# A change to a kernel

A Trainium2 kernel in raw Bass. Each change is traced through the code before it is run; then its result is given, and at the end why.

## The inputs

From the reference program:

~~~python
D_MODEL = 1024
BATCH = 1
SEQ = 512
DEPTH = 4
N_MIXERS = 3
N_MLA_LAYERS = (DEPTH + 2) // 3
N_SWA_LAYERS = (DEPTH + 1) // 3
N_FOX_LAYERS = DEPTH // 3
BLOCK = 128
NEG_INF = -1e30
RMS_EPS = 1e-6
LN_EPS = 1e-5
DEEPNORM_ALPHA = (2 * DEPTH) ** 0.25
DEEPNORM_BETA = (8 * DEPTH) ** -0.25
MLA_HEADS = 16
MLA_NOPE_DIM = 64
MLA_ROPE_DIM = 32
MLA_V_DIM = 64
MLA_Q_RANK = 384
MLA_KV_RANK = 256
ROPE_THETA = 10000.0
MLA_WIDTH = MLA_HEADS * MLA_V_DIM
MLA_IN = MLA_Q_RANK + MLA_KV_RANK + MLA_ROPE_DIM + MLA_WIDTH
SWA_Q_HEADS = 16
SWA_KV_HEADS = 4
SWA_GROUP = SWA_Q_HEADS // SWA_KV_HEADS
SWA_HEAD_DIM = 64
WINDOW = 128
SWA_WIDTH = SWA_Q_HEADS * SWA_HEAD_DIM
SWA_KV_WIDTH = SWA_KV_HEADS * SWA_HEAD_DIM
SWA_IN = 2 * SWA_WIDTH + 2 * SWA_KV_WIDTH
FOX_HEADS = 16
FOX_HEAD_DIM = 64
FOX_WIDTH = FOX_HEADS * FOX_HEAD_DIM
FOX_IN = 4 * FOX_WIDTH + FOX_HEADS
DEPTH_2 = 1
HEAD_DIM = 64
MIX_WIDTH = D_MODEL
GROUP_WIDTH = MIX_WIDTH // 4
CONV_WIDTH = 3
IDX_HEADS = 8
def setup_inputs(seed=0):
    out = dict(first_inputs(seed))
    for name, value in second_inputs(seed + 1).items():
        if name != "x":
            out[name + "_2"] = value
    return out
def setup_inputs(seed=0):
    import zlib
    import numpy as np
    out = dict(_drawn_inputs(seed))
    spreads = {}
    factors = {'mla_q_norm': 8.0, 'mla_kv_norm': 8.0, 'swa_sinks': 7.72, 'g_ple_2': 23.548}
    for name, (base, spread) in spreads.items():
        noise = np.random.default_rng([zlib.crc32(name.encode()), seed]).standard_normal(out[name].shape)
        drawn = base * np.exp(spread * noise) if base else spread * noise
        out[name] = jnp.asarray(drawn.astype(out[name].dtype))
    for name, factor in factors.items():
        out[name] = (out[name] * factor).astype(out[name].dtype)
    return out
~~~

## The kernel

This version passes the check below. Parts that the changes do not touch are left out, as marked.

~~~python
from contextlib import ExitStack
import numpy as np
import concourse.bass as bass
from concourse import mybir
F32 = mybir.dt.float32
F32R = mybir.dt.float32r
I32 = mybir.dt.int32
ALU = mybir.AluOpType
ACT = mybir.ActivationFunctionType
P = 128
S = 512
T = S // P
# ... lines 13 to 19 left out
BIG = 1e32
HD = 64
HEADS = 16
GROUP = 4
ROPE = 32
# ... lines 25 to 41 left out
CAUSAL_KEYS = [128, 256, 384, 512]
# ... lines 43 to 54 left out
def plan_units(w):
# ... lines 56 to 61 left out
    def rows(name, src, n, first=0):
        for k in range(first, first + n):
            units.append((name, 1, D, [(0, 0, D, src[k * P:(k + 1) * P, :])], 0))
    def mla(j):
# ... lines 66 to 74 left out
        def rope(g):
# ... lines 76 to 170 left out
def build(nc, w, consts, out):
    units = plan_units(w)
    ctx = ExitStack()
    with ctx:
        def sb(name, shape, dt=F32):
# ... lines 176 to 190 left out
        ident, ident_r = sb("ident", [P, P]), sb("ident_r", [P, P], F32R)
# ... lines 192 to 212 left out
        banks = ctx.enter_context(nc.psum_tensor("banks", [P, 8, S], F32))
        bank = [banks[:, i, :] for i in range(8)]
# ... lines 215 to 273 left out
        ps_done, ps_free = sem("ps_done"), sem("ps_free")
        pnb, pexp, pinv, pnorm = sem("pnb"), sem("pexp"), sem("pinv"), sem("pnorm")
        pt_done, pt_free = sem("pt_done"), sem("pt_free")
# ... lines 277 to 282 left out
        class Count:
            def __init__(self):
# ... lines 285 to 294 left out
                self.pair = self.sch = self.tch = self.spill = self.back = self.inv = 0
                self.early = False
# ... lines 297 to 302 left out
        for u, unit in enumerate(units):
# ... lines 304 to 314 left out
        class Head:
            def __init__(self, q, k, rows, vb, v, keys, scale, bias, dst, gate=None, sink=None, sel=False, packed=0):
                self.q, self.k, self.rows, self.vb, self.v, self.keys, self.scale = q, k, rows, VV[vb], v, keys, scale
                self.bias, self.dst, self.gate, self.sink, self.sel, self.p0 = bias, dst, gate, sink, sel, packed
                self.window = keys is WINDOW_KEYS
                self.at = [sum(keys[:t]) for t in range(T)]
                self.pn = [256, 256, 256, 128] if self.window else [512, 384, 256, 128]
                self.pt = [0, self.pn[0], self.pn[0] + self.pn[1] + 128, self.pn[0] + self.pn[1]]
            def score(self, b, t):
                return SB[b][:, self.at[t]:self.at[t] + self.keys[t]]
            def tiles(self, j):
                return range(j, min(j + 2, T) if self.window else T)
        class Pair:
            def __init__(self, q, k, vb, va, keys, scale, bias, dst, gate=None, sinks=None, rope=None, aug=None, sel=False):
                self.rope, self.aug, self.sel = rope, aug, sel
                self.q, self.k, self.vb, self.va, self.keys, self.scale = q, k, VV[vb], va, keys, scale
                self.bias, self.dst, self.gate, self.sinks = bias, dst, gate, sinks
                self.window = keys is WINDOW_KEYS
# ... lines 333 to 338 stand in the diff
                    for j in js:
                        self.pt[j] = n
# ... lines 341 to 346 stand in the diff
            def tiles(self, j):
                return range(j, min(j + 2, T) if self.window else T)
            def t_width(self, js):
                return sum(self.pn[j] for j in js)
        def causal(h):
            return lambda t: zmask[:, S - CAUSAL_KEYS[t]:S]
        def mla_pairs():
            return [Pair(3 + i % 2, i % 3, i // 2 % 2, [(i % 2 * 2 + x) * HD for x in range(2)], CAUSAL_KEYS, MLA_SCALE,
                         lambda t, x: zmask[:, S - CAUSAL_KEYS[t]:S], (OTh, OTl, MLA_OUT[i]), gate=i,
                         rope=(QKl if i % 2 else QKh)[:, 5 + i // 2 % 2, :]) for i in range(HEADS // 2)]
# ... lines 357 to 364 left out
        def rel_pairs():
            return [Pair(p, 4 + p, 1 - p // 2, [(p % 2 * 2 + x) * HD for x in range(2)], CAUSAL_KEYS, SCALE,
                         lambda t, x, p=p: G[:, (2 * p + x + 4) % 8, S - CAUSAL_KEYS[t]:S],
                         (OTh, OTl, (6, 7, 4, 5)[p]), sel=p >= 2) for p in range(4)]
        SEL = [None, misc[:, 0:256], misc[:, 256:640], misc[:, 640:1152]]
        WORK = SEL
        SEL_R = [None, OTl[:, 4, 0:256], OTh[:, 4, 0:384], OTh[:, 5, :]]
# ... lines 372 to 395 left out
        def _(pe):
# ... lines 397 to 459 left out
            def early_ln(*names):
                def early(turn):
                    open_half(names[0])
                    open_half(names[1])
                    turn(3)
                    open_half(names[2])
# ... lines 466 to 492 left out
            def value_half(parts, half):
                o = begin()
                for t in (2 * half, 2 * half + 1):
                    ts = slice(t * P, (t + 1) * P)
# ... lines 497 to 510 left out
            def attention(heads, between=None):
                a0 = c.head
                def scores(i):
                    hd, a = heads[i], a0 + i
                    r = slice(0, hd.rows)
                    if a in ready:
                        groups_stored(pe, ready[a])
                    if hd.rows == HD + 2 and i % 2 == 0 and i != 2:
                        pe.wait_ge(aug_in[i % 4 // 2], 16 * (4 * (i // GROUP) + (0 if i % 4 else 8)))
                    for t in (0, 2, 1, 3):
                        if t != 2 and a:
                            pe.wait_ge(s_free, 3 * (a - 1) + S_BANK[t] + 1)
                        ts = slice(t * P, (t + 1) * P)
                        ks = slice((t + 1) * P - hd.keys[t], (t + 1) * P)
                        mm = three(bank[S_BANK[t]][:, S_COL[t]:S_COL[t] + hd.keys[t]],
                                   QKh[r, hd.q, ts], QKl[r, hd.q, ts], QKh[r, hd.k, ks], QKl[r, hd.k, ks], True, True)
                        if t:
                            mm.then_inc(s_done, 1)
                def turn(i):
                    hd, a = heads[i], a0 + i
                    pe.wait_ge(p_done, a + 1)
                    for j in (0, 1, 3, 2):
                        if j != 3 and a:
                            pe.wait_ge(t_free, 3 * (a - 1) + j + 1)
                        for t in hd.tiles(j):
                            col = hd.at[t] + j * P - ((t + 1) * P - hd.keys[t])
                            o = (hd.pn[1] if j == 3 else 0) + (t - j) * P
                            mm = nc.tensor.transpose(bank[PT_BANK[j]][:, o:o + P], SB[a % 2][:, col:col + P], ident[:, :])
                        if j != 1:
                            mm.then_inc(t_done, 1)
                def mix(i):
                    hd, a = heads[i], a0 + i
                    o = begin()
                    if a in ready_v:
                        groups_stored(pe, ready_v[a])
                    pe.wait_ge(t_free, 3 * a + 3)
                    for j in range(T):
                        mm = nc.tensor.matmul(o[0:HD, j * P:j * P + hd.pn[j]], hd.vb[:, j, hd.v:hd.v + HD],
                                              PT[:, hd.pt[j]:hd.pt[j] + hd.pn[j]], start=(j == 0), stop=(j == T - 1),
                                              skip_group_check=True)
                    end(mm)
                scores(0)
                for i in range(len(heads)):
                    if i + 1 < len(heads):
                        scores(i + 1)
                    if between:
                        between(i)
                    turn(i)
                    if i:
# ... lines 560 to 566 stand in the diff
                    if not 0 <= i < n_pairs or ch >= len(pairs[i].s_chunks):
                        return
                    pr = pairs[i]
                    if ch == 0 and a0 + i in ready_q:
                        groups_stored(pe, ready_q[a0 + i])
                    if ch == 0 and a0 + i in ready_rope:
# ... lines 573 to 580 stand in the diff
                    for t in pr.s_chunks[ch]:
                        ts, ks, cols = at(t)
# ... lines 583 to 589 stand in the diff
                    if pr.sel:
                        pe.wait_ge(ident_round, 1)
                        pe.wait_ge(sel_done, max(pr.s_chunks[ch]))
                    for t in pr.s_chunks[ch]:
                        ts, ks, cols = at(t)
                        if pr.aug:
# ... lines 596 to 612 stand in the diff
                def turn(i, x, ch):
                    if i < 0 or ch >= len(pairs[i].t_chunks):
                        return
                    pr, a = pairs[i], a0 + i
# ... lines 617 to 622 stand in the diff
                            col = pr.at[t] + j * P - ((t + 1) * P - pr.keys[t])
                            mm = nc.tensor.transpose(bank[4 + c.tch % 2][:, o:o + P], SBP[a % 2][x][:, col:col + P], ident[:, :])
                            o += P
                    mm.then_inc(pt_done, 1)
                    c.tch += 1
                def mix(i):
                    if i < 0:
                        return
                    pr, a = pairs[i], a0 + i
                    o = begin()
                    if a in ready_pv:
                        groups_stored(pe, ready_pv[a])
                    pe.wait_ge(pt_free, t_first[i] + 2 * len(pr.t_chunks))
                    for j in range(T):
                        for x in range(2):
                            mm = nc.tensor.matmul(o[HD * x:HD * x + HD, j * P:j * P + pr.pn[j]],
                                                  pr.vb[:, j, pr.va[x]:pr.va[x] + HD],
                                                  PTP[x][:, pr.pt[j]:pr.pt[j] + pr.pn[j]], start=(j == 0), stop=(j == T - 1),
                                                  skip_group_check=True)
                    end(mm)
                    mixed_at[a] = c.g
                def step(i, n):
# ... lines 645 to 648 left out
                    elif n == 2:
                        scores(i + 2, 0)
# ... lines 651 to 654 left out
                    elif n == 5:
                        scores(i + 2, 1)
                    elif n == 6:
                        turn(i, 1, 1)
                    elif n == 7:
# ... lines 660 to 665 stand in the diff
                        points = [4]
                        def next_step():
                            if len(todo) >= points[0]:
                                step(i, todo.pop(0))
                            points[0] -= 1
                        ahead(0)
                        step(i, todo.pop(0))
                        step(i, todo.pop(0))
                        woven.append(next_step)
                        ahead(1)
                        ahead(2)
                        woven.pop()
                    for n in todo:
                        step(i, n)
                    fill(i, 1)
                    fill(i, 2)
                    scores(i + 2, 2)
                    mix(i)
                    fill(i, 3)
                c.pair += n_pairs
            def half_step(k, t, half, src, part, first, last):
                ah, al = src(k, slice(t * P, (t + 1) * P))
                hs = slice(half * S, (half + 1) * S)
                return three(bank[2 * t + half][:, :], ah, al, part[0][:, 0, hs], part[1][:, 0, hs], first, last)
# ... lines 690 to 698 left out
            def out_ahead(name, src, k, chunk_at=None):
                pe.wait_ge(ps_free, c.sch)
# ... lines 701 to 710 left out
            def out_rows(name, n, src, first=True, last=True, turned=None, turn_at=None, chunk_at=None, early=None):
# ... lines 712 to 715 left out
                for k in range(n - held):
                    ahead = k < len(begun)
# ... lines 718 to 722 left out
                    for t in range(T):
                        if ahead and t < 2:
                            continue
                        if paired and k == 0 and t == 2:
                            pe.wait_ge(pt_free, c.tch)
# ... lines 728 to 758 left out
            def turn_tile(t, src, ready=None):
# ... lines 760 to 764 left out
                for half in range(2):
                    for i in range(4):
                        ch = 4 * half + i
# ... lines 768 to 773 left out
            def mla(j):
# ... lines 775 to 799 left out
                def rope(g):
# ... lines 801 to 809 left out
                def keys(g):
                    kv.append(unit("kv_up"))
                    h, l = kv[-1]
                    for x in range(2):
                        o = begin()
                        for k in range(2):
                            mm = three(o[:, :], h[:, k, x * P:(x + 1) * P], l[:, k, x * P:(x + 1) * P],
                                       OTh[:, 3 + k, :], OTl[:, 3 + k, :], k == 0, k == 1)
                        end(mm)
                    ready_q[c.pair + 2 * g] = c.g
                def vals(g):
                    h, l = kv[-1]
                    for half in range(2):
                        o = begin()
                        for t in (2 * half, 2 * half + 1):
                            ts = slice(t * P, (t + 1) * P)
# ... lines 826 to 899 left out
            def fill(i, pos):
                if pos == 1 and i < 5:
                    pair_tile("q", i + 3)
                elif (pos == 2 and 0 <= i < 7) or (pos == 0 and i == -1):
                    tile("gate")
            pair_attention(swa_pairs(), fill, lambda k: out_ahead("out", of(OTh, OTl), k))
            vf = []
            def value_part(o, t, n):
                ts = slice(t * P, (t + 1) * P)
# ... lines 909 to 973 left out
            def idx_block(n):
                t, h0 = 1 + n // 2, n % 2 * 4
                keys = CAUSAL_KEYS[t]
# ... lines 977 to 983 left out
                for half in range(2):
                    for p, (qp, kp) in enumerate(((QKh, QKh), (QKh, QKl), (QKl, QKh))):
                        for x in range(2):
                            r = slice(HD * x, HD * x + HD)
                            mm = nc.tensor.matmul(bank[2 * half + x][:, 0:keys], qp[r, h0 // 2 + half, qs], kp[r, 4, 0:keys],
# ... lines 989 to 1012 left out
            def fill(i, pos):
                if pos == 0:
                    if i < 1:
                        pair_tile("q", i + 3)
                    elif i == 2:
                        value_half(parts, 1)
                        released()
                        released()
                        ready_pv[c.pair + 2] = c.g
                elif pos == 1:
                    if i < 1:
                        pair_tile("k", i + 3)
                    elif i == 1:
                        parts.extend([unit("v"), unit("v")])
                        value_half(parts, 0)
            def mixed_ahead(k):
                if k == 0:
                    pe.wait_ge(conv_lo, 2)
                out_ahead("out", src, k, chunk_at)
            def src(k, ts):
                return OTh[:, OUT_ORDER[k], ts], OTl[:, OUT_ORDER[k], ts]
# ... lines 1034 to 1040 stand in the diff
                row_step(k, t, of(XTh, XTl), ple[k], k == 0, False)
            def ple_early(turn):
                for k in range(4):
                    ple.append(unit("ple_gate"))
# ... lines 1045 to 1051 left out
            for lo, hi in ((0, KF_A), (KF_A, KF)):
# ... lines 1053 to 1056 left out
                out_rows("down", hi - lo, lambda k, ts: (ff_dst[lo + k][0][:, ff_dst[lo + k][2], ts],
                                                         ff_dst[lo + k][1][:, ff_dst[lo + k][2], ts]),
                         first=lo == 0, last=lo > 0, turned=lambda t: HT[t % 2], turn_at=TURNS["rms"], chunk_at=lambda k: ff_at[lo + k], early=ple_early)
# ... lines 1060 to 1081 left out
            def project(t):
# ... lines 1083 to 1091 left out
                ts = slice(t * P, (t + 1) * P)
# ... lines 1093 to 1112 left out
        def _(sp):
# ... lines 1114 to 1123 left out
            for u in range(NU):
# ... lines 1125 to 1138 left out
                if u == conv0 + 1:
                    sp.wait_ge(rel_dma, 16 * 8)
                    sp.wait_ge(xt_lo, mark["mixed"])
# ... lines 1142 to 1151 left out
        def _(act):
# ... lines 1153 to 1162 left out
            def early():
                split(c.u + LEAD)
                c.early = True
# ... lines 1166 to 1212 left out
            def attention(heads, between=None):
                a0 = c.head
                def exps(i):
                    hd, a = heads[i], a0 + i
                    b = a % 2
                    act.wait_ge(nb_done, a + 1)
                    for t in range(T):
                        sc = hd.score(b, t)
                        ins = nc.scalar.activation(sc, sc, ACT.Exp, bias=nb[:, b, t:t + 1], scale=hd.scale,
                                                   accum_out=rs[:, b, t:t + 1])
                    if hd.sink is not None:
                        ins = nc.scalar.activation(es[:, b, 0:4], nb[:, b, 0:4], ACT.Exp, bias=sink[:, hd.sink:hd.sink + 1])
                    ins.then_inc(exp_done, 1)
                def turned(i):
                    hd, a = heads[i], a0 + i
                    if i:
                        act.wait_ge(grp, c.g + 1)
                    for n, j in enumerate((0, 1, 2)):
                        act.wait_ge(t_done, 3 * a + n + 1)
                        width = hd.pn[j] + (P if j == 1 else 0)
                        nc.scalar.activation(PT[:, hd.pt[j]:hd.pt[j] + width], bank[PT_BANK[j]][:, 0:width], ACT.Copy)\
                            .then_inc(t_free, 1)
                def store(i):
                    hd = heads[i]
                    h, l, ch, r0 = hd.dst
                    o = group()
                    if hd.gate is None:
                        hi(h[r0:r0 + HD, ch, :], o[0:HD, :])
                    else:
                        from_tmp(h[r0:r0 + HD, ch, :], otmp[r0:r0 + HD, :])
                exps(0)
                for i in range(len(heads)):
                    if between:
                        between(i)
                    if i + 1 < len(heads):
                        if not c.early:
                            early()
                        exps(i + 1)
                    turned(i)
                    if i:
# ... lines 1253 to 1259 stand in the diff
                        return
                    pr, a = pairs[i], a0 + i
                    b, n0 = a % 2, 4 * x
                    act.wait_ge(pnb, 2 * a + x + 1)
                    for t in range(T):
                        sc = pr.score(b, x, t)
                        ins = nc.scalar.activation(sc, sc, ACT.Exp, bias=nb[:, b, n0 + t:n0 + t + 1], scale=pr.scale,
                                                   accum_out=rs[:, b, n0 + t:n0 + t + 1])
                    if pr.sinks is not None:
                        ins = nc.scalar.activation(es[:, b, n0:n0 + 4], nb[:, b, n0:n0 + 4], ACT.Exp,
                                                   bias=sink[:, pr.sinks[x]:pr.sinks[x] + 1])
                    ins.then_inc(pexp, 1)
                def norm(i, x):
                    if not 0 <= i < n_pairs or pairs[i].gate is not None:
                        return
                    pr, b = pairs[i], (a0 + i) % 2
                    c.inv += 1
                    act.wait_ge(pinv, c.inv)
                    for t in range(T):
# ... lines 1279 to 1290 stand in the diff
                                                 bank[4 + c.tch % 2][:, 0:width], ACT.Copy).then_inc(pt_free, 1)
                            c.tch += 1
                def store(i):
                    if i < 0:
                        return
                    pr = pairs[i]
                    h, l, ch = pr.dst
                    if pr.gate is None:
                        src = group()[:, :]
                        fill(i, 3)
                        nc.scalar.activation(h[:, ch, :], src, ACT.Copy).then_inc(po_hi, 1)
                    else:
                        c.g += 1
                        at_group[i] = c.g
                        fill(i, 3)
                def gated_high(i):
                    if i not in at_group:
                        return
                    h, l, ch = pairs[i].dst
                    g = at_group[i]
                    act.wait_ge(bank_free[(g - 1) % 2], (g + 1) // 2)
# ... lines 1312 to 1317 stand in the diff
                    fill(i, 0)
                    turned(i)
                    gated_high(i - 1)
                    if i not in exps_first:
                        exps(i + 1, 0)
                    if not c.early and 0 <= i < n_pairs - 1:
                        early()
                    fill(i, 5)
                    if i not in exps_first:
                        exps(i + 1, 1)
                    norm(i + 1, 0)
                    fill(i, 1)
                    norm(i + 1, 1)
# ... lines 1331 to 1333 left out
                    store(i)
                gated_high(n_pairs - 1)
                c.pair += n_pairs
# ... lines 1337 to 1344 left out
            def turned_tile(t, save=False):
                ts = slice(t * P, (t + 1) * P)
                for half in range(2):
                    act.wait_ge(xt_done, c.xt + 1)
                    c.xt += 1
                    nc.scalar.activation(XTh[:, 4 * half:4 * half + 4, ts],
                                         bank[2 * t + half][:, :].rearrange("p (k n) -> p k n", k=4), ACT.Copy)\
# ... lines 1352 to 1439 left out
            def rope_tables(j, n):
                rows = slice(ROPE * n, ROPE * n + ROPE)
                act.dma_start(COS[rows, :], consts["rope"][0:ROPE, :]).then_inc(rope_in[j], 16)
                act.dma_start(SIN[rows, :], consts["rope"][ROPE:2 * ROPE, :]).then_inc(rope_in[j], 16)
            def mla(j):
# ... lines 1445 to 1475 left out
                def rope(g):
# ... lines 1477 to 1481 left out
                def keys(g, x):
                    if x == 0:
                        advance()
                    hi(QKh[:, (2 * g + x) % 3, :], group()[:, :])
# ... lines 1486 to 1488 left out
                def fill(i, pos):
                    if i == -2:
                        if pos == 0:
                            rope(0)
                            query(0)
                            keys(0, 0)
                            keys(0, 1)
                            rotated(0)
                            vals(0)
                            query(1)
                    elif i % 2 and i < 5:
                        g = (i + 3) // 2
# ... lines 1501 to 1514 stand in the diff
                            vals(g)
                    elif pos == 1 and i < 7:
                        advance()
# ... lines 1518 to 1520 left out
                pair_attention(mla_pairs(), fill)
# ... lines 1522 to 1538 left out
            nc.scalar.activation(ident_r[:, :], ident[:, :], ACT.Copy).then_inc(ident_round, 1)
# ... lines 1540 to 1543 left out
            act.dma_start(misc[:, 0:256], consts["window"]).then_inc(win_in, 16)
# ... lines 1545 to 1563 left out
            def fill(i, pos):
                if pos == 1 and i < 5:
                    query_pair(i + 3)
                elif (pos == 2 and 0 <= i < 7) or (pos == 0 and i == -1):
                    advance()
                    gate(i + 1)
                elif pos == 3 and i >= 0:
                    rel_rows(i)
# ... lines 1572 to 1593 left out
            def aug_rows(g):
                rows = QKl if g % 2 else QKh
# ... lines 1596 to 1658 left out
            def idx_block(n):
                keys = CAUSAL_KEYS[1 + n // 2]
                for h in range(4):
# ... lines 1662 to 1666 left out
                    nc.scalar.activation(RELU[h][:, 0:keys], bank[h][:, 0:keys], ACT.Relu).then_inc(idx_r, 1)
# ... lines 1668 to 1709 left out
            def fill(i, pos):
                if pos == 0:
                    if i < 1:
                        pair_tile(i + 3)
                    elif i == 2:
                        values(1)
                elif pos == 1:
                    if i < 1:
                        pair_tile(i + 7)
                    elif i == 1:
                        advance()
# ... lines 1721 to 1727 stand in the diff
            rms_tail(KD, lambda t: x_spill[t])
            for lo, hi_m in ((0, KF_A), (KF_A, KF)):
                for m in range(lo, hi_m):
# ... lines 1731 to 1734 left out
                    h, l, ch = ff_dst[m]
                    from_tmp(h[:, ch, :])
                if lo == 0:
                    advance(hi_m)
                    act.wait_ge(w_mid, mark["y3"])
                    nc.scalar.activation(Y3[:, 0:S], bank[6][:, :], ACT.Copy).then_inc(y3, 1)
# ... lines 1741 to 1745 left out
            for t in range(T):
                act.wait_ge(y_done, c.tile + max(1, 2 * t))
                for half in range(2):
                    ins = nc.scalar.activation(G[:, 2 * t + half, :], bank[2 * t + half][:, :], ACT.Sigmoid)
                ins.then_inc(ple_sg, 1)
        @block.vector
        def _(dve):
# ... lines 1753 to 1757 left out
            def group():
                dve.wait_ge(grp, c.g + 1)
                c.g += 1
                return bank[place.get(c.g - 1, PROJ + (c.g - 1) % 2)]
# ... lines 1762 to 1798 left out
            def attention(heads, between=None):
                a0 = c.head
                def maxima(i):
# ... lines 1802 to 1828 left out
                def norm(i):
                    hd, a = heads[i], a0 + i
                    b = a % 2
                    dve.wait_ge(exp_done, a + 1)
                    if hd.sink is not None:
                        link(nc.vector.tensor_tensor(rs[:, b, 0:4], rs[:, b, 0:4], es[:, b, 0:4], ALU.add))
                    link(nc.vector.reciprocal(ri[:, b, 0:4], rs[:, b, 0:4]))
                    for t in range(T):
                        ins = nc.vector.tensor_scalar(hd.score(b, t), hd.score(b, t), ri[:, b, t:t + 1], None, ALU.mult)
                    ins.then_inc(p_done, 1)
                outs = {}
                def gated(i):
                    hd = heads[i]
                    o = outs[i] = (group(), c.g)
                    rows = slice(hd.dst[3], hd.dst[3] + HD)
                    if hd.gate is not None:
                        groups_stored(dve, c.g - 1)
                        nc.vector.scalar_tensor_tensor(otmp[rows, :], o[0][0:HD, :], 0.5, G[rows, hd.gate, :],
                                                       ALU.mult, ALU.mult)\
                            .then_inc(g_tmp, 1)
                def rest(i):
                    hd = heads[i]
                    h, l, ch, r0 = hd.dst
                    o, g = outs[i]
                    rows = slice(r0, r0 + HD)
                    src = o[0:HD, :] if hd.gate is None else otmp[rows, :]
                    lo(l[rows, ch, :], src, h[rows, ch, :]).then_inc(bank_free[(g - 1) % 2], 1)
                maxima(0)
                for i in range(len(heads)):
                    norm(i)
# ... lines 1859 to 1862 left out
                    if i + 1 < len(heads):
                        maxima(i + 1)
                    if i:
                        gated(i - 1)
                rest(len(heads) - 2)
                gated(len(heads) - 1)
# ... lines 1869 to 1875 stand in the diff
                    if not 0 <= i < n_pairs or ch >= len(pairs[i].s_chunks):
                        return
                    pr, a = pairs[i], a0 + i
                    b = a % 2
                    if ch == 0 and pr.window:
# ... lines 1881 to 1884 left out
                        link(ins)
                    dve.wait_ge(ps_done, c.sch + 1)
                    for x in range(2):
# ... lines 1888 to 1894 stand in the diff
                    c.sch += 1
                    if ch < len(pr.s_chunks) - 1:
                        return
                    dve.wait_ge(ps_free, c.sch)
# ... lines 1899 to 1906 left out
                def norm(i, x):
                    if not 0 <= i < n_pairs:
                        return
                    pr, a = pairs[i], a0 + i
                    b, ns = a % 2, slice(4 * x, 4 * x + 4)
                    dve.wait_ge(pexp, 2 * a + x + 1)
                    if pr.sinks is not None:
                        link(nc.vector.tensor_tensor(rs[:, b, ns], rs[:, b, ns], es[:, b, ns], ALU.add))
                    if pr.gate is None:
                        nc.vector.reciprocal(ri[:, b, ns], rs[:, b, ns]).then_inc(pinv, 1)
                        return
                    link(nc.vector.reciprocal(ri[:, b, ns], rs[:, b, ns]))
                    for t in range(T):
                        ins = nc.vector.tensor_scalar(pr.score(b, x, t), pr.score(b, x, t), ri[:, b, 4 * x + t:4 * x + t + 1],
                                                      None, ALU.mult, ALU.add, accum_out=unused[:, t:t + 1])
                    ins.then_inc(pnorm, 1)
                def mixed(i):
                    if i < 0:
                        return
                    pr, a = pairs[i], a0 + i
                    h, l, ch = pr.dst
# ... lines 1928 to 1938 left out
                def low_part(i, src):
                    h, l, ch = pairs[i].dst
                    dve.wait_ge(po_hi, a0 + i + 1)
                    return nc.vector.tensor_tensor(l[:, ch, :], src, h[:, ch, :].bitcast(F32), ALU.subtract)
                def gated_low(i):
# ... lines 1944 to 1949 stand in the diff
                    gated_low(i - 1)
                    fill(i, 4)
                    norm(i + 1, 0)
                    if i in norm_first:
                        norm(i + 1, 1)
                    fill(i, 1)
                    if i not in norm_last and i not in norm_first:
                        norm(i + 1, 1)
                    fill(i, 2)
                    maxima(i + 2, 2)
                    if i < 0:
                        fill(i, 3)
                    mixed(i)
                    if i in norm_last:
                        norm(i + 1, 1)
                    fill(i, 6)
                gated_low(n_pairs - 1)
                c.tch += 2 * len(pairs[0].t_chunks) * n_pairs
                c.pair += n_pairs
            def low(t):
                ts = slice(t * P, (t + 1) * P)
                for half in range(2):
                    dve.wait_ge(xt_hi, c.xt + 1)
                    c.xt += 1
                    ks = slice(4 * half, 4 * half + 4)
                    nc.vector.tensor_tensor(XTl[:, ks, ts], bank[2 * t + half][:, :].rearrange("p (k n) -> p k n", k=4),
                                            XTh[:, ks, ts].bitcast(F32), ALU.subtract).then_inc(xt_lo, 1)
# ... lines 1977 to 1984 left out
            def ln_tail(i):
# ... lines 1986 to 2010 left out
                def norm(n):
                    if n == 0:
                        dve.wait_ge(gain_in, 16)
                    h_norm(n, ROWS[n], V[:, :, :].rearrange("p a b -> p (a b)"))
# ... lines 2015 to 2057 left out
            def mla(j):
# ... lines 2059 to 2100 left out
                def rope(g):
# ... lines 2102 to 2111 left out
                def low_rope(g, p):
                    rows = (QKl if p else QKh)[:, 5 + g % 2, :]
                    dve.wait_ge(g_hi, hi_rope[g] + p)
                    for x in range(2):
                        r = HD * x + ROPE * p
                        o = HD * x + ROPE * (1 - p)
                        ins = nc.vector.tensor_tensor(rows[o:o + ROPE, :], RA[r:r + ROPE, :], rows[r:r + ROPE, :].bitcast(F32), ALU.subtract)
                    ins.then_inc(rope_done, 1)
                def keys(g, x):
                    o = group()
                    stored(lo(QKl[:, (2 * g + x) % 3, :], o[:, :], QKh[:, (2 * g + x) % 3, :]))
                def fill(i, pos):
                    if i == -2:
                        if pos == 0:
                            rope(0)
                            query(0)
                            rope_sum()
                            keys(0, 0)
                            keys(0, 1)
# ... lines 2131 to 2135 left out
                            if j:
                                dve.wait_ge(x_out, 16 * T * 3)
                    elif i % 2 and i < 5:
                        g = (i + 3) // 2
# ... lines 2140 to 2155 stand in the diff
                            low_rope(g, 0)
                            c.g += 2
                        elif pos == 6:
                            low_rope(g, 1)
# ... lines 2160 to 2165 left out
                pair_attention(mla_pairs(), fill, norm_last=(1, 3))
# ... lines 2167 to 2188 left out
            def fill(i, pos):
                if pos == 0 and i == -2:
                    dve.wait_ge(x_out, 16 * T)
                elif pos == 1 and i < 5:
                    query_pair(i + 3)
                elif (pos == 2 and 0 <= i < 7) or (pos == 0 and i == -1):
                    gate(i + 1)
                    gate_at[i + 1] = c.g
            pair_attention(swa_pairs(), fill, norm_first=(-1,))
            ln_tail(1)
            for rows in (QKh, QKl):
                for slot in (6, 7):
                    nc.vector.memset(rows[:, slot, :].bitcast(F32), 1.0).then_inc(fx_m, 1)
# ... lines 2202 to 2273 left out
            def top(n):
                for _ in range(min(n, len(rounds))):
# ... lines 2276 to 2278 left out
                    if t not in rounds:
                        nc.vector.tensor_scalar(SEL_R[t], WORK[t], TAKEN / 2, NEG, ALU.is_gt, ALU.mult).then_inc(sel_done, 1)
# ... lines 2281 to 2326 left out
            def fill(i, pos):
# ... lines 2328 to 2334 left out
                elif pos == 1:
                    if i < 0:
                        top(2)
                    if i < 1:
                        pair_tile(i + 7)
                    elif i == 1:
# ... lines 2341 to 2347 stand in the diff
                    c.g += 1
                    o = group()
                    groups_stored(dve, c.g - 1)
                    h, l, ch = ff_dst[m]
                    nc.vector.tensor_tensor(otmp[:, :], o[:, :], SG[m % 2], ALU.mult).then_inc(g_tmp, 1)
                    stored(lo(l[:, ch, :], otmp[:, :], h[:, ch, :]))
                if lo_m == 0:
                    dve.wait_ge(w_mid, mark["y3"])
                    nc.vector.tensor_copy(Y3[:, S:2 * S], bank[7][:, :]).then_inc(y3, 1)
# ... lines 2357 to 2361 left out
            for t in range(T - 1):
# ... lines 2363 to 2366 left out
                for half in range(2):
                    hs = slice(half * S, half * S + S)
                    ins = nc.vector.tensor_tensor(YT[:, hs], bank[2 * t + half][:, :], G[:, 2 * t + half, :], ALU.mult)
# ... lines 2370 to 2374 left out
            for n, (lo, hi) in enumerate(LAST_PIECES):
                dve.wait_ge(y_done, c.tile + 2 * T + n)
                link(nc.vector.tensor_tensor(YT[:, lo:hi], bank[LAST_BANKS[n]][:, 0:hi - lo],
# ... lines 2378 to 2465 left out
def tables():
# ... lines 2467 to 2475 left out
    rope = np.concatenate([cos, cos, -sin, sin])
    dist = q + P - np.arange(2 * P)[None, :]
    window = np.where((dist >= 0) & (dist < P), dist, BIG).astype(f)
# ... lines 2479 to 2490 left out
def kernel(**inputs):
    cols = {n: np.asarray(inputs[n]) for n in ("mla_q_norm", "mla_kv_norm", "fox_b_f", "pool_scale_2", "rel_bias_2", "conv_w_2")}
# ... lines 2493 to 2512 left out
~~~

## The check

Each version is built for the chip and then run in the instruction-level simulator with its race detector on. The run must end, and the outputs must be finite and agree with the reference within bounds. A version can fail by a data race, a semaphore race, a deadlock, NaN or inf, wrong values, a read of memory that it has not written, or a refusal by the build. The simulator fills memory that was never written with NaN and refuses most reads of bytes that still belong to an earlier tile.

## Change 1, to the kernel above

~~~diff
--- before.py
+++ after.py
@@ -333,6 +333,7 @@
                 self.at = [sum(keys[:t]) for t in range(T)]
                 self.pn = [256, 256, 256, 128] if self.window else [512, 384, 256, 128]
                 self.s_chunks = [(0, 1), (2, 3)] if self.window else [(2, 0), (1,), (3,)] if sel else [(2, 0), (3,), (1,)]
+                self.apart = not self.window and not sel
                 self.t_chunks = [(0, 1), (2, 3)] if self.window else [(0,), (1, 3), (2,)]
                 self.pt, n = {}, 0
                 for js in self.t_chunks:
@@ -341,6 +342,8 @@
                         n += self.pn[j]
             def score(self, b, x, t):
                 return SBP[b][x][:, self.at[t]:self.at[t] + self.keys[t]]
+            def s_bank(self, ch, n):
+                return 2 * ch if self.apart else 2 * (n % 2)
             def s_col(self, t):
                 ts = next(ts for ts in self.s_chunks if t in ts)
                 return sum(self.keys[u] for u in ts[:ts.index(t)])
@@ -560,7 +563,7 @@
                         mix(i - 1)
                 mix(len(heads) - 1)
                 c.head += len(heads)
-            def pair_attention(pairs, fill, ahead):
+            def pair_attention(pairs, fill, ahead, spread=True):
                 a0, n_pairs = c.pair, len(pairs)
                 t_first = [c.tch + 2 * len(pairs[0].t_chunks) * i for i in range(n_pairs)]
                 def scores(i, ch):
@@ -573,8 +576,14 @@
                         pe.wait_ge(rope_done, ready_rope[a0 + i])
                     if ch == 0 and pr.aug and i % 2 == 0:
                         pe.wait_ge(aug_in[pr.aug[2]], 16 * 4)
-                    if c.sch >= 2:
+                    if pr.apart and ch == 2:
+                        if c.tch:
+                            pe.wait_ge(pt_free, c.tch)
+                    elif pr.apart and ch == 1 and c.sch >= 3:
+                        pe.wait_ge(ps_free, c.sch - 2)
+                    elif c.sch >= 2:
                         pe.wait_ge(ps_free, c.sch - 1)
+                    b0 = pr.s_bank(ch, c.sch)
                     def at(t):
                         return (slice(t * P, (t + 1) * P), slice((t + 1) * P - pr.keys[t], (t + 1) * P),
                                 slice(pr.s_col(t), pr.s_col(t) + pr.keys[t]))
@@ -583,7 +592,7 @@
                         for n, (qp, kp) in enumerate(((QKh, QKh), (QKh, QKl), (QKl, QKh))):
                             for x in range(2):
                                 r = slice(HD * x, HD * x + HD)
-                                mm = nc.tensor.matmul(bank[2 * (c.sch % 2) + x][:, cols], qp[r, pr.q, ts], kp[r, pr.k, ks],
+                                mm = nc.tensor.matmul(bank[b0 + x][:, cols], qp[r, pr.q, ts], kp[r, pr.k, ks],
                                                       start=n == 0 and t == pr.s_chunks[ch][0],
                                                       stop=n == 2 and pr.rope is None and not pr.aug and not (pr.sel and t),
                                                       skip_group_check=True)
@@ -596,17 +605,17 @@
                             rows, r0, _ = pr.aug
                             for x in range(2):
                                 r = slice(HD * x + r0, HD * x + r0 + 4)
-                                mm = nc.tensor.matmul(bank[2 * (c.sch % 2) + x][:, cols], rows[r, 6, ts], rows[r, 7, ks],
+                                mm = nc.tensor.matmul(bank[b0 + x][:, cols], rows[r, 6, ts], rows[r, 7, ks],
                                                       start=False, stop=True, skip_group_check=True)
                         if pr.sel and t:
                             for x in range(2):
-                                mm = nc.tensor.matmul(bank[2 * (c.sch % 2) + x][:, cols], ident_r[:, :], SEL_R[t],
+                                mm = nc.tensor.matmul(bank[b0 + x][:, cols], ident_r[:, :], SEL_R[t],
                                                       start=False, stop=True, skip_group_check=True)
                         if pr.rope is not None:
                             for n, kp in enumerate((QKh, QKl)):
                                 for x in range(2):
                                     r = slice(HD * x, HD * x + HD)
-                                    mm = nc.tensor.matmul(bank[2 * (c.sch % 2) + x][:, cols], pr.rope[r, ts], kp[r, 7, ks],
+                                    mm = nc.tensor.matmul(bank[b0 + x][:, cols], pr.rope[r, ts], kp[r, 7, ks],
                                                           start=False, stop=n == 1, skip_group_check=True)
                     mm.then_inc(ps_done, 1)
                     c.sch += 1
@@ -617,6 +626,8 @@
                     pe.wait_ge(pnorm, 2 * a + x + 1)
                     if c.tch >= 2:
                         pe.wait_ge(pt_free, c.tch - 1)
+                    if pr.apart and x == 0 and ch == 0:
+                        pe.wait_ge(ps_free, c.sch)
                     o = 0
                     for j in pr.t_chunks[ch]:
                         for t in pr.tiles(j):
@@ -660,6 +671,23 @@
                         turn(i, 1, 2)
                 for i in range(-2, n_pairs):
                     fill(i, 0)
+                    if spread and 0 <= i < n_pairs - 1:
+                        step(i, 0)
+                        step(i, 1)
+                        fill(i, 1)
+                        step(i, 3)
+                        step(i, 4)
+                        if pairs[i].window:
+                            step(i, 6)
+                        fill(i, 2)
+                        if not pairs[i].window:
+                            step(i, 6)
+                            step(i, 7)
+                        for ch in range(3):
+                            scores(i + 2, ch)
+                        mix(i)
+                        fill(i, 3)
+                        continue
                     todo = [0, 1, 4, 2, 3, 6, 5, 7] if pairs[0].window and i == 0 else list(range(8))
                     if i == n_pairs - 1:
                         todo = [n for n, ch in ((0, 0), (1, 1), (3, 2), (4, 0), (6, 1), (7, 2)) if ch < len(pairs[i].t_chunks)]
@@ -1034,7 +1062,7 @@
             def chunk_at(k):
                 return at_mixed if k < 4 else mixed_at[c.pair - 8 + k]
             pe.wait_ge(idx_r, 24)
-            pair_attention(rel_pairs(), fill, mixed_ahead)
+            pair_attention(rel_pairs(), fill, mixed_ahead, spread=False)
             out_rows("out", KD, src, turned=lambda t: HT[t % 2], turn_at=TURNS["rms"], chunk_at=chunk_at, early=early_ff)
             ple = []
             def ple_step(k, t):
@@ -1253,7 +1281,7 @@
                         store(i - 1)
                 store(len(heads) - 1)
                 c.head += len(heads)
-            def pair_attention(pairs, fill, exps_first=()):
+            def pair_attention(pairs, fill, exps_first=(), spread=True):
                 a0, n_pairs = c.pair, len(pairs)
                 def exps(i, x):
                     if not 0 <= i < n_pairs:
@@ -1279,12 +1307,14 @@
                         sc = pr.score(b, x, t)
                         ins = nc.scalar.activation(sc, sc, ACT.Copy, scale=ri[:, b, 4 * x + t:4 * x + t + 1])
                     ins.then_inc(pnorm, 1)
-                def turned(i):
+                def turned(i, *only):
                     if i < 0:
                         return
                     pr = pairs[i]
                     for x in range(2):
-                        for js in pr.t_chunks:
+                        for ch, js in enumerate(pr.t_chunks):
+                            if only and (x, ch) not in only:
+                                continue
                             act.wait_ge(pt_done, c.tch + 1)
                             width = pr.t_width(js)
                             nc.scalar.activation(PTP[x][:, pr.pt[js[0]]:pr.pt[js[0]] + width],
@@ -1312,6 +1342,25 @@
                     nc.scalar.activation(h[:, ch, :], otmp[:, :], ACT.Copy).then_inc(po_hi, 1)
                 at_group = {}
                 for i in range(-2, n_pairs):
+                    if spread and 0 <= i < n_pairs - 1:
+                        fill(i, 0)
+                        turned(i, (0, 0), (0, 1))
+                        gated_high(i - 1)
+                        exps(i + 1, 0)
+                        if not c.early:
+                            early()
+                        fill(i, 5)
+                        fill(i, 1)
+                        if pairs[i].window:
+                            turned(i, (1, 0), (1, 1))
+                        else:
+                            turned(i, (0, 2), (1, 0))
+                        exps(i + 1, 1)
+                        fill(i, 2)
+                        if not pairs[i].window:
+                            turned(i, (1, 1), (1, 2))
+                        store(i)
+                        continue
                     if i in exps_first:
                         exps(i + 1, 0)
                         exps(i + 1, 1)
@@ -1501,14 +1550,12 @@
                         if pos == 5:
                             rope(g)
                             query(i + 3)
-                            if i > 0:
-                                keys(g, 0)
                         elif pos == 1:
                             if i < 0:
                                 advance()
                                 gate(2)
-                                keys(g, 0)
                         elif pos == 2:
+                            keys(g, 0)
                             keys(g, 1)
                             rotated(g)
                         elif pos == 3:
@@ -1721,7 +1768,7 @@
                         values(0)
                 elif pos == 5 and i == 2:
                     advance()
-            pair_attention(rel_pairs(), fill, (2,))
+            pair_attention(rel_pairs(), fill, (2,), spread=False)
             groups_stored(act, c.g)
             reload(lambda t: x_spill[t], ROWS[0])
             vectors(4, w["g_mix_post_2"][0], w["g_ffn_pre_2"][0])
@@ -1869,7 +1916,7 @@
                 rest(len(heads) - 1)
                 c.head += len(heads)
             gate_at = {}
-            def pair_attention(pairs, fill, norm_last=(), norm_first=()):
+            def pair_attention(pairs, fill, norm_last=(), norm_first=(), spread=True):
                 a0, n_pairs = c.pair, len(pairs)
                 t_first = [c.tch + 2 * len(pairs[0].t_chunks) * i for i in range(n_pairs)]
                 def maxima(i, ch):
@@ -1888,7 +1935,7 @@
                         if ch == 0 and i >= 2:
                             dve.wait_ge(pt_done, t_first[i - 2] + (x + 1) * len(pr.t_chunks))
                         for t in pr.s_chunks[ch]:
-                            o = bank[2 * (c.sch % 2) + x][:, pr.s_col(t):pr.s_col(t) + pr.keys[t]]
+                            o = bank[pr.s_bank(ch, c.sch) + x][:, pr.s_col(t):pr.s_col(t) + pr.keys[t]]
                             ins = nc.vector.tensor_tensor_reduce(pr.score(b, x, t), o, pr.bias(t, x), 1.0, -3e38,
                                                                  ALU.add, ALU.max, mx[:, b, 4 * x + t:4 * x + t + 1])
                     ins.then_inc(ps_free, 1)
@@ -1944,6 +1991,22 @@
                     if i >= 0 and pairs[i].gate is not None:
                         low_part(i, otmp[:, :]).then_inc(po_lo, 1)
                 for i in range(-2, n_pairs):
+                    if spread and 0 <= i < n_pairs - 1:
+                        fill(i, 0)
+                        gated_low(i - 1)
+                        fill(i, 4)
+                        norm(i + 1, 0)
+                        fill(i, 1)
+                        fill(i, 2)
+                        if i not in norm_last:
+                            norm(i + 1, 1)
+                        for ch in range(3):
+                            maxima(i + 2, ch)
+                        mixed(i)
+                        if i in norm_last:
+                            norm(i + 1, 1)
+                        fill(i, 6)
+                        continue
                     fill(i, 0)
                     maxima(i + 2, 0)
                     maxima(i + 2, 1)
@@ -2140,16 +2203,13 @@
                         if pos == 4:
                             rope(g)
                             query(i + 3)
-                            if i > 0:
-                                keys(g, 0)
                             rope_sum()
                         elif pos == 1:
                             if i < 0:
                                 gate(2)
                                 gate_at[2] = c.g
                         elif pos == 2:
-                            if i < 0:
-                                keys(g, 0)
+                            keys(g, 0)
                             keys(g, 1)
                             rope_high(g)
                         elif pos == 3:
@@ -2341,7 +2401,7 @@
                         c.g += 1
                 elif pos == 3 and i == -1:
                     top(48)
-            pair_attention(rel_pairs(), fill)
+            pair_attention(rel_pairs(), fill, spread=False)
             rms_tail(4)
             for lo_m, hi_m in ((0, KF_A), (KF_A, KF)):
                 for m in range(lo_m, hi_m):
~~~

### Trace

1. Hunks in order.
   - Pair gains `apart`, true for causal pairs without `sel`.
   - `s_bank` gives score banks 0/1, 2/3, 4/5 for chunks 0, 1, 2 of apart pairs, and the old `2 * (n % 2)` otherwise.
   - PE `pair_attention` gains `spread`.
   - The PE `scores` waits on `ps_free` are rewritten, and chunk 2 of an apart pair waits on `pt_free` instead.
   - Four matmul targets become `bank[b0 + x]`.
   - PE `turn` gains `ps_free >= c.sch` at x = 0, ch = 0.
   - The PE loop gains a regrouped body for 0 <= i < n_pairs - 1.
   - The rel call passes `spread=False`.
   - ACT gets `turned(i, *only)` and a matching body; MLA `keys(g, 0)` moves to pos 2; the rel call passes `spread=False`.
   - DVE reads `s_bank`, gets a matching body, moves `keys(g, 0)` to pos 2, and its rel call passes `spread=False`.

2. Transpose order in the spread body, causal. PE issues (0,0), (0,1), fill 1, (0,2), (1,0), fill 2, (1,1), (1,2). ACT copies `(0, 0), (0, 1)`, then `(0, 2), (1, 0)`, then `(1, 1), (1, 2)`. `c.tch` advances identically, six per pair. For window pairs, step 3 returns because ch 2 >= 2, leaving (0,0), (0,1), (1,0), (1,1) on both sides. The order agrees.

3. Can the spread body deadlock? Take i = 1 in MLA. PE `turn(1,0,0)` needs `pnorm` and `ps_free >= c.sch`, which is maxima(2,2), issued by DVE at i = 0. ACT copies two chunks, does `gated_high(0)`, then `exps(2, 0)`, whose `pnb` also comes from DVE's i = 0. DVE `norm(2, 0)` needs that exp. Fill 1 groups are taken by ACT after only the first two copies, and PE has issued those before fill 1. Fill 2 groups are taken after (1,0), also already issued. With `norm_last`, DVE delays `norm(2,1)` past `mixed(1)`, whose mix needs only pair 1's copies. No cycle appears in printed lines.

4. Does moving `keys(g, 0)` change the group order? ACT had rope, query, keys0, keys1 for i > 0 and rope, query, gate, keys0, keys1 for i = -1. Afterwards the sequences are the same, since pos 1 does nothing for i = 1 and 3. DVE is likewise unchanged in group order; `rope_sum()` now precedes `keys(g, 0)` for i > 0, as it already did for i = -1. The PE fill for MLA is left out.

5. Banks 0 to 3. Let s be `c.sch` at pair k, chunk 0. Chunk 0 waits `ps_free >= s - 1`, so the previous pair's chunks 0 and 1 (s-3, s-2) are read. Chunk 1 has `c.sch` = s+1 and waits `c.sch - 2` = s - 1, covering the previous chunk 1 in banks 2/3. In rel, non-apart pair 2 follows apart pair 1: chunk 0 waits s - 1, and both banks 0/1 and 2/3 are read by then. Its later chunks use the old rule. These reuses are ordered.

6. Banks 4/5 in a middle trip. `scores(i+2, 2)` comes after all transposes of pair i and waits `pt_free >= c.tch`, so ACT has emptied both banks. The next transposes, `turn(i+1, 0, 0)`, wait `ps_free >= c.sch`, so DVE has read the scores. That wait also protects `scores(i+3, 2)`. It exists only if there is a turn for pair i+1 >= 0.

7. Banks 4/5 in the first trips. At i = -2 PE writes `scores(0, 2)`; at i = -1 it writes `scores(1, 2)` to the same banks. `turn(-1, ...)` returns at `if i < 0`. Which wait on PE covers maxima(0,2), that is `ps_free >= s0 + 3`?
   - `scores(1, 0)`: `c.sch` = s0+3, waits s0+2.
   - `scores(1, 1)`: `c.sch` = s0+4, waits s0+2.
   - `scores(1, 2)`: `c.sch` = s0+5, takes the branch `pr.apart and ch == 2`, waits only `pt_free >= c.tch`, a count met by earlier transposes.

   The removed rule waited `c.sch - 1` = s0+4 here. No direct wait remains; an indirect one must be sought per call.

8. MLA. At i = -1 DVE handles rope and query (fill 4), gate, then keys, all after maxima(0,2) in its queue. If the unseen PE `begin()` enforces two-bank reuse through `bank_free`, the keys groups need earlier i = -1 groups released, which orders maxima(0,2) indirectly, provided PE issues them before `scores(1, 2)`. SWA pairs are not apart. Fox fills are left out.

9. Rel, where pairs 0 and 1 are apart (`sel=p >= 2`). Printed fills give one tile each: q for pair 1 at (-2, 0), k for pair 1 at (-2, 1), q for pair 2 at (-1, 0), k for pair 2 at (-1, 1). DVE queue: top(3), q1, maxima(0,0), maxima(0,1), top(2), k1, maxima(0,2), top(3), then q2. PE before `scores(1, 2)`: q2 reuses q1's bank, scores(1,0) and scores(1,1) need pair 1's q and k stored, and k2 reuses k1's bank. Every release named there lies before maxima(0,2) on DVE. ACT's `exps(0, 0)` does follow it through `pnb`, but k2's matmuls need no later ACT result unless weight splitting has no lead; those lines are left out.

10. Does engine order help? PE and DVE are separate queues. The Trainium skill's PSUM page states that TensorE writing while VectorE reads the same bank and quadrant is a collision even at other addresses. Pair 0 chunk 2 is t = 1, columns 0 to 255 of banks 4 and 5, and pair 1 chunk 2 starts over exactly those columns. DVE will often be early enough in time, yet no printed wait makes it so.

11. Legality. The chunk is 256 fp32 columns, 1 KiB in a 2 KiB bank. `start` remains on the first matmul of each chunk, and banks 4/5 hold nothing live then by `pt_free`. Transposes do not accumulate. `unused`, `ri` and `rs` indices are unchanged. Whether `place` puts a group in banks 4/5 is left out.

12. Weighing. The steady state is closed by the new wait in `turn`. The prologue is not: in rel, `scores(1, 2)` writes banks 4/5 with no visible ordering after maxima(0,2) reads them. The forecast is a data race on PSUM. The doubt lies in the unseen `begin`, `unit` and splitting code, which could add an order.

Verdict before the run: it fails with a data race (chance of passing: 36 in 100).

### Result

The version failed with a data race.

~~~text
PsumBankConflict: PSUM bank conflict (core 0): PE WRITE(banks) and the earlier DVE READ(banks) both use PSUM bank 4, partitions 0-31, and nothing orders them: the earlier instruction is DVE instruction #727 and engine PE is only synchronized with DVE instructions through #725.
Prior Instruction I-15082 : DVE TENSOR_TENSOR_REDUCE_ADD_MAX wait:S[ps_done]>=43 out=[dt.float32@AB_set+2688:[[8192, 128], [1, 256]], dt.float32@mx_set+1:[[16, 128], [1, 1]]] in=[dt.float32@banks_set+2048:[[4096, 128], [1, 256]], dt.float32@zmask_set+256:[[512, 128], [1, 256]], -300000000000000000000000000000000000000, 1] isa_opcode=174 verify=True op_name=TENSOR_TENSOR_REDUCE_ADD_MAX rd1_en=True subdim=0 shape=CustomDveShape.TTSS imm2=0.0 row=1 perf_max=0 stateful=False 
Current Instruction I-3620 :  PE Matmult wait:S[pt_free]>=80 out=[dt.float32@banks_set+2048:[[4096, 128], [1, 256]]] in=[dt.float32r@QKh_set+2048:[[4096, 64], [1, 256]], dt.float32r@QKh_set+640:[[4096, 64], [1, 128]]] start_tensor_calc=True stop_tensor_calc=False tile_size=(64, 128) tile_position=(0, 0) 
~~~

## Trying a fix

Step 7 found it. Against bank 4, PE's `pt_free` >= 80 is `scores(1, 2)`; DVE's `ps_done` >= 43 with `zmask` is `maxima(0, 2)`, instruction #727, likely in the fox call, not step 9's rel. `scores` must wait for `ps_free` >= `c.sch - 2`, protecting every call.

~~~diff
--- before.py
+++ after.py
@@ -578,4 +578,6 @@
                         pe.wait_ge(aug_in[pr.aug[2]], 16 * 4)
                     if pr.apart and ch == 2:
+                        if c.sch > 2:
+                            pe.wait_ge(ps_free, c.sch - 2)
                         if c.tch:
                             pe.wait_ge(pt_free, c.tch)
~~~

For pair 1, `c.sch` is s0 + 5, so the wait asks for s0 + 3, exactly the increment of `maxima(0, 2)`. DVE issues it in trip -2, before anything that needs `scores(1, 2)`, and the removed rule asked for one more, so no deadlock should follow. Later trips already meet the count through `turn`. The remaining risk is a second fault behind this one, in left-out fills or in groups that `place` puts into banks 4 and 5; a pass is more likely. Chance of passing: 82 in 100.

The patched version passed the check.

The run confirms that the added wait orders PE's write after DVE's read; the patched version was not run on a chip. It cures the fault and keeps banks 4/5 for chunk 2. It gives up only the unsafe overlap. In later trips it repeats order that `turn` supplies. A fuller wait at `scores(1, 0)` would also do, with more order. That the call is Fox rests on left-out lines.

## Why change 1 failed

The rule is that TensorE may write a PSUM bank and quadrant only when it is ordered after the read there by another engine that still needs the old contents. The Trainium skill's PSUM page says that a TensorE write and a VectorE read on one bank and quadrant collide unarbitrated; an early write would also replace unread scores. Before the change, causal scores alternated between banks 0/1 and 2/3 under the `c.sch - 1` wait, and in the printed lines of this routine only `turn` wrote banks 4/5; the banks that `begin` gives to `mix` are left out.

The trace in hindsight. The trace's forecast of a data race was right. Step 7 decided it.
Step 11 is false in "banks 4/5 hold nothing live then by `pt_free`": `pt_free` covers only the transposes, and nothing ordered DVE's read of pair 0's chunk 2 scores before that write.
Step 12 places the race "in rel". The first report is in the call after SWA, which step 8 left open as "Fox fills are left out".
Steps 8, 9 and 12 rested on unseen `begin`, `unit` and splitting lines. The result settles that these gave no order in the reported call. Whether rel would also have raced was not shown, since the first run stopped earlier; the patched version has the same wait for rel's apart pairs.

To carry over. When score chunks move to PSUM banks shared with transposes, check the prologue trips where `turn` returns early: each reuse must be ordered after the previous chunk's reader, by a direct wait or through other waits, and the transposes' `pt_free` alone does not do that.
